# A change to a kernel

A Trainium2 kernel in raw Bass. Each change is traced through the code before it is run; then its result is given, and at the end why.

## The inputs

From the reference program:

~~~python
D_MODEL = 1024
BATCH = 1
SEQ = 512
DEPTH = 2
N_EVEN = (DEPTH + 1) // 2
N_ODD = DEPTH // 2
DN_ALPHA = (2 * DEPTH) ** 0.25
DN_BETA = (8 * DEPTH) ** -0.25
LN_EPS = 1e-5
RWKV_WIDTH = D_MODEL // 2
RWKV_HEAD_DIM = 64
RWKV_HEADS = RWKV_WIDTH // RWKV_HEAD_DIM
W_LORA = 64
A_LORA = 64
G_LORA = 128
RWKV_GN_EPS = 64e-5
RWKV_COLS = 3 * RWKV_WIDTH + W_LORA + A_LORA + G_LORA
RWKV_SPLITS = [RWKV_WIDTH, 2 * RWKV_WIDTH, 3 * RWKV_WIDTH, 3 * RWKV_WIDTH + W_LORA, 3 * RWKV_WIDTH + W_LORA + A_LORA]
LRU_WIDTH = D_MODEL // 2
LRU_BLOCKS = 8
LRU_BLOCK = LRU_WIDTH // LRU_BLOCKS
LRU_C = 8.0
LRU_CONV = 4
EVEN_IN = RWKV_COLS + 2 * LRU_WIDTH
EVEN_MIX = RWKV_WIDTH + LRU_WIDTH
CONF_WIDTH = D_MODEL // 2
CONF_CONV = 31
SSM_INNER = D_MODEL
SSM_HEAD_DIM = 64
SSM_HEADS = SSM_INNER // SSM_HEAD_DIM
SSM_GROUPS = 2
SSM_HEADS_PER_GROUP = SSM_HEADS // SSM_GROUPS
SSM_STATE = 128
SSM_CONV = 4
SSM_CHUNK = 128
SSM_XBC = SSM_INNER + 2 * SSM_GROUPS * SSM_STATE
N_MEM = 256
~~~

The reference program's inputs, by name, type and shape:

~~~text
x: float32 [1, 512, 1024]
mem: float32 [1, 256, 1024]
ev_w_in: float32 [1, 1024, 2816]
ev_mu: float32 [1, 1792]
ev_w0: float32 [1, 512]
ev_w2: float32 [1, 64, 512]
ev_a0: float32 [1, 512]
ev_a2: float32 [1, 64, 512]
ev_g2: float32 [1, 128, 512]
ev_k_k: float32 [1, 512]
ev_k_a: float32 [1, 512]
ev_r_k: float32 [1, 8, 64]
ev_gn_g: float32 [1, 512]
ev_gn_b: float32 [1, 512]
ev_lru_conv_w: float32 [1, 4, 512]
ev_lru_conv_b: float32 [1, 512]
ev_lru_wa: float32 [1, 8, 64, 64]
ev_lru_ba: float32 [1, 512]
ev_lru_wx: float32 [1, 8, 64, 64]
ev_lru_bx: float32 [1, 512]
ev_lru_lam: float32 [1, 512]
ev_w_out: float32 [1, 1024, 1024]
od_w_in: float32 [1, 1024, 3600]
od_cf_conv_w: float32 [1, 31, 512]
od_cf_conv_b: float32 [1, 512]
od_cf_ln_g: float32 [1, 512]
od_cf_ln_b: float32 [1, 512]
od_ssm_conv_w: float32 [1, 4, 1536]
od_ssm_conv_b: float32 [1, 1536]
od_dt_bias: float32 [1, 16]
od_a_log: float32 [1, 16]
od_d_skip: float32 [1, 16]
od_ssm_norm_g: float32 [1, 1024]
od_w_out: float32 [1, 1536, 1024]
xa_wq: float32 [2, 1024, 1024]
xa_wk: float32 [2, 1024, 1024]
xa_wv: float32 [2, 1024, 1024]
xa_wo: float32 [2, 1024, 1024]
ffn_w1: float32 [2, 1024, 4096]
ffn_w2: float32 [2, 4096, 1024]
ln_mix_g: float32 [2, 1024]
ln_mix_b: float32 [2, 1024]
ln_mem_g: float32 [2, 1024]
ln_mem_b: float32 [2, 1024]
ln_ffn_g: float32 [2, 1024]
ln_ffn_b: float32 [2, 1024]
~~~

## The kernel

This version passes the check below. Parts that the changes do not touch are left out, as marked.

~~~python
from collections import deque
from contextlib import ExitStack
import concourse.bass as bass
from concourse import mybir
F32 = mybir.dt.float32
F32R = mybir.dt.float32r
ALU = mybir.AluOpType
ACT = mybir.ActivationFunctionType
AX_X = mybir.AxisListType.X
P = 128
T = 512
D = 1024
KD = D // P
NT = T // P
MEM = 256
HALF = 512
CHUNK = 1024
W_SLOTS = 3
PAD = 4
PW = PAD + T
ALPHA = 4.0 ** 0.25
LN_EPS = 1e-5
GN_EPS = 64e-5
HEADS_XA = 4
D_FF = 4096
QUARTERS = 4
RC = 64
NRC = T // RC
RD = 64
SC = 128
NSC = T // SC
CONF_TAPS = 31
POOL_TAPS = 14
DVE_TAPS = CONF_TAPS - POOL_TAPS - 1
CP = 32
VARIANCE_ADDED = 5
ROWS_BY_POOL = {2: 2, 4: 7, 6: 10}
SQUARES_ADDED = {1: 8, 2: 11, 3: 12, 5: 13, 6: 14}
RUN_IN = 20
NEG_EXP_HALF = -0.6065306597126334
ORDER0 = [12, 13, 0, 1, 4, 5, 8, 9, 2, 3, 6, 7, 10, 11, 14, 15, 16, 17, 18, 19, 20, 21]
IN0 = [("in0_0", 2), ("in0_1", 4), ("in0_2", 4), ("in0_3", 2), ("in0_4", 2), ("in0_5", 2), ("in0_6", 2), ("in0_7", 4)]
PLACE0 = [(_name, _i) for _name, _count in IN0 for _i in range(_count)]
PLACE1 = [(("cgate", "cval")[_i % 2], _i // 2) for _i in range(8)] + [("dtin", 0)] + [("xbc", _i) for _i in range(12)] + \
    [("zin", _i) for _i in range(8)]
STREAM = []
for _l in range(2):
    STREAM += IN0 if _l == 0 else [("in1", 29)]
    STREAM += [(f"out{_l}", 8 if _l == 0 else 12),
               (f"k{_l}", 8), (f"v{_l}", 8), (f"q{_l}", 8), (f"wo{_l}", 8)]
    for _q in range(QUARTERS):
        STREAM += [(f"up{_l}_{_q}", 8), (f"down{_l}_{_q}", 8)]
FIRST = {}
_n = 0
for _name, _count in STREAM:
    FIRST[_name] = _n
    _n += _count
N_CHUNKS = _n
SOURCE = list(range(N_CHUNKS))
SOURCE[FIRST["in1"]:FIRST["in1"] + 8] = [FIRST["in1"] + _i for _i in (4, 0, 5, 1, 6, 2, 7, 3)]
VEC_TILES = [("mu", 14), ("w0", 4), ("a0", 4), ("kk", 4), ("ka", 4), ("rk", 4), ("gng", 4), ("gnb", 4),
             ("lcw", 16), ("lcb", 4), ("lba", 4), ("lbx", 4), ("lam", 4),
             ("ccw", CONF_TAPS * 4), ("ccb", 4), ("clg", 4), ("clb", 4),
             ("scw", 48), ("scb", 12), ("sng", 8), ("dsk", 8), ("lng", 48), ("lnb", 48), ("dtb", 1), ("alog", 1)]
VEC = {}
_n = 0
for _name, _count in VEC_TILES:
    VEC[_name] = _n
    _n += _count
N_VEC = _n
TILES = []
for _l in range(2):
    if _l == 0:
        TILES += [IN0[0], IN0[1], ("rdec0", 2), ("ra0", 2), IN0[2], ("rss0", 1), IN0[3], ("rnb0", 2), ("rbon0", 2), IN0[4],
                  IN0[5], ("rdec1", 2), ("ra1", 2), IN0[6], ("rss1", 1), ("in0_7", 2), ("rnb1", 2), ("in0_7", 2), ("rprod0", 8), ("rtok0", 8), ("rbon1", 2),
                  ("rw0", 2), ("rprod1", 8), ("rtok1", 8), ("lru", 8), ("rw1", 2)]
        for _v in range(1, 6):
            TILES += [(f"ryt0_{_v}", 1), (f"ryt1_{_v}", 1)]
            TILES += [(f"rz0_{_v}", 1), (f"rz1_{_v}", 1)]
        TILES += [("rgt0", 4), ("rgt1", 4), ("rg", 4), ("rat0", 4), ("rat1", 4)]
# ... lines 81 to 89 stand in the diff
            TILES += INSERTED.get(_i, []) + [(PLACE1[_i][0], 1)] + [("lnt0_2", 1)] * (_i == 1)
        TILES += [("csum", 1), ("yoff", 2), ("sbc0", 2), ("sbc1", 2)]
        for _h in range(8):
            TILES += [(f"sbc{_h + 2}", 2)] * (_h < 6) + [(f"sy{_h}", 1)]
            TILES += [("free csum", 0)] * (_h == 1) + [("free crb", 0)] * (_h == 4) + [("crb", 1)] * (_h == 2) + [("rsum", 1)] * (_h in (5, 7))
        TILES += [("out1", 4), ("rbc0", 1), ("free rsum", 0), ("rbc1", 1), ("free rsum", 1), ("turn", 4), ("out1", 4)]
    TILES += [(f"k{_l}", 8), (f"lnt{_l}_0", 6), (f"v{_l}", 2), (f"lnt{_l}_0", 2), (f"v{_l}", 2), (f"q{_l}", 6), (f"s{_l}", 2),
              (f"q{_l}", 1), (f"s{_l}", 2), (f"q{_l}", 1), (f"pt{_l}_0", 2), (f"s{_l}", 2), (f"pt{_l}_0", 2), (f"s{_l}", 2),
              (f"pv{_l}_0", 2), (f"pt{_l}_1", 2), (f"pv{_l}_0", 1), (f"pt{_l}_1", 2), (f"pv{_l}_0", 1), (f"pv{_l}_1", 4), (f"wo{_l}", 8),
              (f"lnt{_l}_1", 7)]
    for _q in range(QUARTERS):
        TILES += [(f"up{_l}_0", 2), (f"lnt{_l}_1", 1), (f"up{_l}_0", 6)] if _q == 0 else [(f"up{_l}_{_q}", 8)]
        TILES += [(f"down{_l}_{_q}", 8)]
    if _l == 0:
        TILES += [("lnt0_2", 7)]
TILES += [("gain", 4)]
BANK = {}
AFTER = {}
TILE_OWNER = []
_made = {}
_free = deque(range(8))
_last = [None] * 8
for _name, _count in TILES:
    if _name == "turn":
        _free.rotate(-_count)
        continue
    if _name in ("free cacc", "free rsum", "free csum", "free crb"):
        _free.append(BANK[_name[5:], _count])
        continue
    for _i in range(_made.get(_name, 0), _made.get(_name, 0) + _count):
        _b = _free.popleft()
        BANK[_name, _i] = _b
        AFTER[_name, _i] = _last[_b]
        _last[_b] = (_name, _i + 1)
        TILE_OWNER.append((_name, _i + 1))
        if _name not in ("cacc", "rsum", "csum", "crb"):
            _free.append(_b)
    _made[_name] = _made.get(_name, 0) + _count
TILES = [_tile for _tile in TILES if _tile[0] not in ("free cacc", "free rsum", "free csum", "free crb", "turn")]
FAMILY, BEFORE = {}, {}
_seen = {}
for _name, _count in TILES:
    _kind = _name.rstrip("0123456789_")
    FAMILY[_name] = _kind
    BEFORE.setdefault(_name, _seen.get(_kind, 0))
    _seen[_kind] = _seen.get(_kind, 0) + _count
GROUP = {"rdec": "rlora", "ra": "rlora", "rg": "rlora", "rgt": "rt", "rat": "rt",
         "cmean": "c", "csum": "c", "crb": "c"}
for _name in "rss rnb rbon rprod rtok rw lru ryt rz rback stok slast sxt sbt scb sst yoff sbc sy rbc".split():
    GROUP[_name] = _name
RELEASED = {("rst", 1): 3, ("rst", 2): 4, ("rst", 3): 7, ("rst", 4): 7,
            ("ro", 1): 3, ("ro", 2): 4, ("ro", 3): 7, ("ro", 4): 8}
MADE = {_kind: [] for _kind in GROUP.values()}
_n = 0
for _name, _i in TILE_OWNER:
    if FAMILY[_name] in GROUP:
        _n += 1
        MADE[GROUP[FAMILY[_name]]].append(_n)
def build(nc, x_tok, x_feat, mem_feat, weights, vectors, lora, lru_w, ln_rows, out):
    with ExitStack() as ctx:
        base = (nc.sbuf_base + 31) // 32 * 32
        place = {"at": base}
        def sb(name, shape, dt=F32, at=None):
            size = 4
            for n in shape[1:]:
                size *= n
            if at is None:
                at = place["at"]
                place["at"] = at + (size + 31) // 32 * 32
            return nc.alloc_sbuf_tensor_at(name, shape, dt, offset=at)
        w_raw = sb("w_raw", [P, W_SLOTS, CHUNK])
        w_hi = sb("w_hi", [P, W_SLOTS, CHUNK], F32R)
        w_lo = sb("w_lo", [P, W_SLOTS, CHUNK], F32R)
        h_at = place["at"]
        h = sb("h", [P, NT, D])
        act_at = place["at"]
        act_hi = sb("act_hi", [P, 12, T], F32R)
        act_lo = sb("act_lo", [P, 12, T], F32R)
        aux_at = place["at"]
        aux_hi = sb("aux_hi", [P, 8, T], F32R)
# ... lines 170 to 263 left out
        cacc = sb("cacc", [P, 4, T], at=after_p1 + 4 * (CP + T) * 4)
# ... lines 265 to 525 left out
        def _(pe):
# ... lines 527 to 935 left out
            def dt_tokens():
                pe.wait_ge(S("s_acum"), 1)
                for m in range(2):
                    o = take("stok", m)
# ... lines 940 to 942 left out
            def dt_last():
                o = take("slast", 0)
                pe.wait_ge(*out_sem("stok", 2))
                pe.matmul(o[:, 0:64], lastrow[:], stm[:, 1].rearrange("p c h -> p (c h)"), start=True, stop=True)\
                    .then_inc(S("mixer_mm"), 1)
            def values_to_tokens(c):
                pe.wait_ge(S("s_conv"), 8)
                for q in range(2):
                    o = take("sxt", 2 * c + q)
# ... lines 952 to 985 left out
            def channel_mean():
                o = take("cmean", 0)
                for j in range(4):
                    pe.wait_ge(S("cacc_out"), j + 1)
                    last = pe.matmul(o[:], ones[:], cacc[:, j], start=(j == 0), stop=(j == 3))
# ... lines 991 to 1141 left out
        def _(act):
# ... lines 1143 to 1414 left out
                values_hi(0, 2, 3)
                probs_hi(1, 2, 4)
                values_hi(0, 3, 4)
                values_hi(1, 0, 4)
                for i in range(7):
                    (chunk if i < 6 else ahead)(f"wo{l}", i)
                ln_std(3 * l + 1)
                split(FIRST[f"up{l}_0"] + 2)
                for k in range(KD):
                    feature_hi(l, 1, k)
            def mlp(l):
                for q in range(QUARTERS):
                    for i in range(8):
                        chunk(f"up{l}_{q}", i)
                        n = 8 * q + i
                        done(act.activation(stage[:, n % 2], bank(f"up{l}_{q}", i)[:], ACT.Relu), "up_out")
                        act.wait_ge(*of(f"up{l}_{q}", "_sq", i + 1))
                        done(act.activation(aux_hi[:, i], stage[:, 2 + n % 2], ACT.Copy), "up_hi")
                    for i in range(8 if q < 3 else 7):
                        (chunk if i < 6 or q < 3 else ahead)(f"down{l}_{q}", i)
                ln_std(3 * l + 2)
                if l == 0:
                    split(FIRST["in1"] + 2)
            for i in range(8):
                (chunk if i < 7 else ahead)("out0", i)
                if i == 2:
                    memory_in(0)
                if i == 4:
                    memory(0)
            attention(0)
            mlp(0)
            for k in range(KD):
                feature_hi(0, 2, k)
            def conf_product(n):
                j, k = divmod(n, POOL_TAPS)
                src = cu[:, j, CP - (CONF_TAPS - 1) + k:CP - (CONF_TAPS - 1) + k + T]
                added = (POOL_TAPS - 1) * j + k
                if k == 0:
                    act.wait_ge(S("cval_out"), j + 1)
                    if j >= 2:
                        act.wait_ge(S("cacc_out"), j - 1)
                    done(act.activation(cacc2[:, j % 2], src, ACT.Copy, scale=V("ccw", j)), "c_prod")
                else:
                    if added > 2:
                        act.wait_ge(S("pool_add"), added - 2)
                    done(act.activation(cprod[:, added % 2], src, ACT.Copy, scale=V("ccw", 4 * k + j)), "c_prod")
            def conf_first(j):
                act.wait_ge(S("cval_out"), j + 1)
                act.wait_ge(*out_sem(*AFTER["cacc", j]))
                at = CP - (CONF_TAPS - 1) + POOL_TAPS
                done(act.activation(bank("cacc", j)[:], cu[:, j, at:at + T], ACT.Identity, bias=V("ccb", j),
                                    scale=V("ccw", 4 * POOL_TAPS + j)), "c_first")
            def ssd_first(m):
                if m >= 2:
                    act.wait_ge(S("s_conv"), m - 1)
                done(act.activation(sconv[:, m % 2], bank("xbc", m)[:], ACT.Identity, bias=V("scb", m),
                                    scale=V("scw", 36 + m)), "s_first")
            def head_row(hp):
                if hp >= 3:
                    act.wait_ge(*made("sbc", 2 * hp - 4))
                else:
                    act.wait_ge(S("masks"), 2)
                for q in range(2):
                    hd = 2 * hp + q
                    done(act.activation(head_sums[hp % 3][:, q], to_sums[:], ACT.Copy, scale=heads16[0:HK, hd:hd + 1]),
                         "s_head")
            def ssd_gate(m):
                act.wait_ge(S("xbc_out"), m + 1)
                done(act.activation(p1[:, XS + m, PAD:PW], sconv[:, m % 2], ACT.Silu), "s_conv")
            for i in range(29):
                chunk("in1", i)
                stg, n = PLACE1[i]
                if stg == "cgate":
                    done(act.activation(p1[:, 4 + n, PAD:PW], bank(stg, n)[:], ACT.Sigmoid), "cgate_out")
                elif stg == "dtin":
                    done(act.activation(p1[0:16, DT, PAD:PW], bank(stg, n)[0:16], ACT.Identity,
                                        bias=vec[0:16, VEC["dtb"]:VEC["dtb"] + 1]), "dtin_out")
                elif stg == "xbc":
                    ssd_first(n)
                elif stg == "zin":
# ... lines 1495 to 1502 stand in the diff
                if i == 8:
                    ahead("in1", 9)
                    raw = p1[0:16, DT, PAD:PW]
                    step(act.activation(sdt[:, 0], raw, ACT.Abs))
                    step(act.activation(sdt[:, 0], sdt[:, 0], ACT.Exp, scale=-1.0))
                    step(act.activation(small[0:16, 200:201], vec[0:16, VEC["alog"]:VEC["alog"] + 1], ACT.Exp))
                    done(act.activation(sdt[:, 0], sdt[:, 0], ACT.Ln, bias=1.0), "s_sums")
                if i == 12:
                    act.wait_ge(S("s_acum"), 1)
                    done(act.activation(sums_hi[:], sdt[:, 1], ACT.Copy), "s_sums")
                if i == 22:
                    act.wait_ge(S("s_alo"), 1)
                    step(act.activation(to_sums[0:16], sums_hi[:].bitcast(F32), ACT.Copy))
                    step(act.activation(from_sums[64:80], sums_hi[:].bitcast(F32), ACT.Copy))
                    done(act.activation(from_sums[96:112], to_sums[32:48], ACT.Copy), "s_sums")
                if 10 <= i < 22:
                    ssd_gate(i - 10)
                if i == 17:
                    act.wait_ge(*made("slast", 1))
                    done(act.activation(stm[:, 3], bank("slast", 0)[:, 0:64].rearrange("p (c h) -> p c h", c=NSC),
                                        ACT.Copy), "slast_out")
                if i == 22:
                    act.wait_ge(S("s_dte"), 1)
                    step(act.activation(stm[:, 2], stm[:, 2], ACT.Exp))
                    step(act.activation(stm[:, 3], stm[:, 3], ACT.Exp))
                    done(act.activation(small[:, GROWTH:GROWTH + 64], stm[:, 1].rearrange("p c h -> p (c h)"), ACT.Exp),
                         "s_dtee")
                if i == 23:
                    for q in range(2):
                        act.wait_ge(*made("sbt", q + 1))
                        done(act.activation(bt[:, 2 * q:2 * q + 2].rearrange("p c n -> p (c n)"), bank("sbt", q)[:],
                                            ACT.Copy), "sbt_out")
                if i == 25:
                    act.wait_ge(S("cacc_out"), 4)
                    for g in range(2):
                        act.wait_ge(*made("scb", g + 1))
                        done(act.activation(cbt[:, g], bank("scb", g)[:], ACT.Copy), "scb_out")
                    for g in range(2):
                        act.wait_ge(*made("sst", g + 1))
                        done(act.activation(prev[:, 0, g * HALF:g * HALF + HALF], bank("sst", g)[:], ACT.Copy), "sst_out")
                if i == 26:
                    head_row(0)
                    head_row(1)
                    ahead("in1", 27)
                    for j in range(4):
                        act.wait_ge(S("c_cent"), j + 1)
                        done(act.activation(csq[:, j], cacc[:, j], ACT.Square), "c_sq")
            split(FIRST["out1"] + W_SLOTS)
            def decays(hp):
                for m in range(2):
                    act.wait_ge(*made("sbc", 2 * hp + m + 1))
                    if hp >= 2:
                        act.wait_ge(*made("sy", hp - 1))
                    dst = mts[:, 2 * (hp % 2):2 * (hp % 2) + 2, 256 * m:256 * m + 256]
                    done(act.activation(dst.rearrange("p q (c l) -> p c q l", c=2),
                                        bank(f"sbc{hp}", m)[:].rearrange("p (c q l) -> p c q l", c=2, q=2), ACT.Exp),
                         "sbc_out")
            def mix_hi(first, last):
                for i in range(first, last):
                    act.wait_ge(S("mix_f1"), i - 3)
                    done(act.activation(act_hi[:, i], p1[:, YT1[i], PAD:PW], ACT.Copy), "mix_hi")
            def root(g):
                act.wait_ge(S("rsum_mm"), g + 1)
                at = RROOT + 4 * g
                done(act.activation(small[:, at:at + 4], bank("rsum", g)[:, 0:4], ACT.Sqrt, bias=eps[:, 0:1],
                                    scale=1.0 / 512), "rsum_out")
            decays(0)
            decays(1)
            head_row(3)
            act.wait_ge(*made("c", 2))
            done(act.activation(small[:, CROOT:CROOT + 4], bank("csum", 0)[:, 0:4], ACT.Sqrt, bias=eps[:, 0:1],
                                scale=1.0 / 512), "csum_out")
            def conf_gate(j):
                act.wait_ge(S("crb_out"), 1)
                step(act.activation(cacc[:, j], cacc[:, j], ACT.Silu, bias=V("clb", j), scale=V("clg", j)))
                done(act.activation(act_hi[:, j], cacc[:, j], ACT.Copy), "conf_hi")
            for hp in range(8):
                if hp < 6:
                    decays(hp + 2)
                if hp in (1, 3):
# ... lines 1583 to 1605 left out
        def _(dve):
# ... lines 1607 to 2000 left out
                        row_max(0)
                        row_max(1)
                    if i == 6:
                        inverse_sums(0, 2)
                        row_max(2)
                        row_max(3)
                inverse_sums(2, 4)
                probs_lo(0, 0, 2)
                row_max(4)
                row_max(5)
                row_max(6)
                inverse_sums(4, 5)
                probs_lo(0, 2, 4)
                inverse_sums(5, 6)
                row_max(7)
                inverse_sums(6, 7)
                split(FIRST[f"wo{l}"] + W_SLOTS)
                inverse_sums(7, 8)
                values_lo(0, 0, 2)
                probs_lo(1, 0, 2)
                values_lo(0, 2, 3)
                probs_lo(1, 2, 4)
                values_lo(0, 3, 4)
                values_lo(1, 0, 4)
                for half in range(2):
                    for i in range(4 - half):
                        (chunk if i < 3 - half else ahead)(f"wo{l}", 4 * half + i)
                        if half == 0:
                            scale_rows(3 * l, i)
                            shift_rows(3 * l, i)
                    residual(f"wo{l}", half, True, 3 * l + 1)
                for k in range(KD):
                    feature_lo(l, 1, k)
            def mlp(l):
                for q in range(QUARTERS):
                    for i in range(8):
                        chunk(f"up{l}_{q}", i)
                        n = 8 * q + i
                        dve.wait_ge(*of(f"up{l}_{q}", "_out", i + 1))
                        done(tt(stage[:, 2 + n % 2], stage[:, n % 2], stage[:, n % 2], MUL), "up_sq")
                        dve.wait_ge(*of(f"up{l}_{q}", "_hi", i + 1))
                        done(tt(aux_lo[:, i], stage[:, 2 + n % 2], f(aux_hi[:, i]), SUB), "up_lo")
                    for half in range(2):
                        at_end = half if q == QUARTERS - 1 else 0
                        for i in range(4 - at_end):
                            (chunk if i < 3 - at_end else ahead)(f"down{l}_{q}", 4 * half + i)
                            if q == 0 and half == 0:
                                scale_rows(3 * l + 1, i)
                                shift_rows(3 * l + 1, i)
                        residual(f"down{l}_{q}", half, q == 0, 3 * l + 2 if q == QUARTERS - 1 else None)
            dve.wait_ge(S("h_moved"), 16)
            for half in range(2):
                for i in range(4):
                    (chunk if i < 3 else ahead)("out0", 4 * half + i)
                    if half and i == 0:
                        memory(0)
                residual("out0", half, True, 0)
            attention(0)
            mlp(0)
            for k in range(KD):
                feature_lo(0, 2, k)
            def conf_taps(first, last):
                for n in range(first, last):
                    j, k = divmod(n, DVE_TAPS)
                    k += POOL_TAPS + 1
                    at = CP - (CONF_TAPS - 1) + k
                    acc = bank("cacc", j)[:]
                    dve.wait_ge(S("c_first"), j + 1)
                    step(stt(acc, cu[:, j, at:at + T], V("ccw", 4 * k + j), acc, MUL, ADD))
            def conf_sum(j):
                dve.wait_ge(S("pool_add"), (POOL_TAPS - 1) * (j + 1))
                done(tt(cacc[:, j], bank("cacc", j)[:], cacc2[:, j % 2], ADD), "cacc_out")
            def ssd_conv(m):
                x_, d_ = bank("xbc", m), sconv[:, m % 2]
                dve.wait_ge(S("s_first"), m + 1)
                for k in range(1, 4):
                    ins = stt(d_[:, k:T], x_[:, 0:T - k], V("scw", 12 * (3 - k) + m), d_[:, k:T], MUL, ADD)
                    if k < 3:
                        step(ins)
                    else:
# ... lines 2081 to 2087 stand in the diff
                for q in range(2):
                    dve.wait_ge(*made("sxt", 2 * c + q + 1))
                    done(tt(by_head(xdt(c)[:, q * HALF:q * HALF + HALF]), by_head(bank("sxt", 2 * c + q)[:]),
                            bc(stm[:, 0, c, 8 * q:8 * q + 8], 64), MUL), "sxt_out")
            def next_state(c):
                for g in range(2):
                    dve.wait_ge(*out_sem("sst", 2 * c - 2 + g + 1))
                    cols = slice(g * HALF, g * HALF + HALF)
                    nxt = by_head(prev[:, c, cols])
                    step(tt(nxt, by_head(prev[:, c - 1, cols]), bc(stm[:, 3, c, 8 * g:8 * g + 8], 64), MUL))
                    dve.wait_ge(*made("sst", 2 * c + g + 1))
                    done(tt(nxt, nxt, by_head(bank("sst", 2 * c + g)[:]), ADD), "sst_out")
            def grown(c):
                dve.wait_ge(S("h_moved"), 32)
                for g in range(2):
                    dve.wait_ge(*made("yoff", 2 * c - 2 + g + 1))
                    done(tt(by_head(yoff[:, c - 1, g * HALF:g * HALF + HALF]), by_head(bank("yoff", 2 * c - 2 + g)[:]),
                            bc(done_of(GROWTH, c)[:, 8 * g:8 * g + 8], 64), MUL), "yoff_out")
            counts["sst_out"] = 2
            step(dve.memset(cu[:, :, 0:CP], 0.0))
            for i in range(29):
                if i < 10:
                    split(FIRST["in1"] + i + W_SLOTS)
                if i < 4:
                    scale_rows(2, i)
                    shift_rows(2, i)
                if 2 <= i < 10 and i % 2 == 0:
                    j = i // 2 - 1
                    dve.wait_ge(S("cgate_out"), j + 1)
                    dve.wait_ge(S("chunk_done"), FIRST["in1"] + i)
                    done(tt(cu[:, j, CP:CP + T], bank("cval", j)[:], p1[:, 4 + j, PAD:PW], MUL), "cval_out")
                if 10 <= i < 22:
                    ssd_conv(i - 10)
                if 20 <= i < 24:
                    values(i - 20)
                if i >= 10:
                    split(FIRST["in1"] + i + W_SLOTS)
                if i:
                    conf_taps(taps_by(i - 1), taps_by(i))
                if i in (10, 14, 20, 25):
                    conf_sum((10, 14, 20, 25).index(i))
                if i == 10:
                    dve.wait_ge(S("s_sums"), 1)
                    dve.wait_ge(S("masks"), 2)
                    raw = p1[0:16, DT, PAD:PW]
                    step(stt(sdt[:, 0], raw, 0.0, sdt[:, 0], ALU.max, ADD))
                    step(dve.tensor_scalar(raw, sdt[:, 0], small[0:16, 200:201], -1.0, MUL, MUL))
                    done(dve.tensor_tensor_scan(sdt[:, 1], m_scan[0:16], raw, 0.0, MUL, ADD), "s_acum")
                if i == 15:
                    for m in range(2):
                        dve.wait_ge(*made("stok", m + 1))
                        done(dve.tensor_copy(stm[:, m].rearrange("p c h -> p (c h)"), bank("stok", m)[:, 0:64]),
                             "stok_out")
                if i == 16:
                    dve.wait_ge(S("masks"), 4)
                    dve.wait_ge(S("s_sums"), 2)
                    done(tt(to_sums[32:48], sdt[:, 1], f(sums_hi[:]), SUB), "s_alo")
                if i == 18:
                    dve.wait_ge(S("slast_out"), 1)
                    done(tt(stm[:, 2], stm[:, 3], stm[:, 1], SUB), "s_dte")
                if i == 26:
                    next_state(1)
                    grown(1)
                if i == 27:
                    next_state(2)
                    dve.wait_ge(*made("c", 1))
                    for j in range(4):
                        ins = stt(cacc[:, j], bank("cmean", 0)[:], -1.0 / 512, cacc[:, j], MUL, ADD)
                        done(ins, "c_cent")
                    done(dve.tensor_copy(small[:, 255:256], small[:, 254:255]), "cmean_out")
                if i == 28:
                    grown(2)
            split(FIRST["out1"] + W_SLOTS)
            grown(3)
            def scores(hp):
                for n in (2 * hp, 2 * hp + 1):
                    dve.wait_ge(S("sbc_out"), 2 * hp + 2)
                    done(tt(mt(n), mt(n), cbt[:, hp // 4], MUL), "s_mt")
            def rstd(g):
                dve.wait_ge(S("rsum_out"), g + 1)
# ... lines 2168 to 2179 left out
            def conf_lo(j):
                dve.wait_ge(S("conf_hi"), j + 1)
                done(tt(act_lo[:, j], cacc[:, j], f(act_hi[:, j]), SUB), "mix_lo")
            def conf_norm(first, last):
                dve.wait_ge(*made("c", 3))
                for j in range(first, last):
                    step(tt(cacc[:, j], cacc[:, j], bank("crb", 0)[:], MUL))
# ... lines 2187 to 2294 left out
~~~

## The check

Each version is built for the chip and then run in the instruction-level simulator with its race detector on. The run must end, and the outputs must be finite and agree with the reference within bounds. A version can fail by a data race, a semaphore race, a deadlock, NaN or inf, wrong values, a read of memory that it has not written, or a refusal by the build. The simulator fills memory that was never written with NaN and refuses most reads of bytes that still belong to an earlier tile.

## Change 1, to the kernel above

~~~diff
--- before.py
+++ after.py
@@ -81,9 +81,9 @@
         TILES += [("rst", 4), ("ro", 4)]
         TILES += [("out0", 4), ("rback", 4), ("turn", 4), ("out0", 4)]
     else:
-        INSERTED = {2: [("cacc", 1)], 5: [("cacc", 1)], 8: [("cacc", 1)], 14: [("cacc", 1)],
-                    12: [("free cacc", 0)], 15: [("stok", 2)], 16: [("free cacc", 1)], 18: [("slast", 1)],
-                    20: [("sxt", 2)], 21: [("free cacc", 2), ("sxt", 2)], 22: [("sxt", 2)], 23: [("sxt", 2)],
+        INSERTED = {2: [("cacc", 1)], 5: [("cacc", 1)], 10: [("cacc", 1)],
+                    12: [("free cacc", 0)], 15: [("free cacc", 1), ("stok", 2)], 18: [("slast", 1)],
+                    20: [("cacc", 1), ("sxt", 2)], 21: [("free cacc", 2), ("sxt", 2)], 22: [("sxt", 2)], 23: [("sxt", 2)],
                     24: [("sbt", 2), ("scb", 2)], 25: [("sst", 2)], 26: [("free cacc", 3), ("sst", 2), ("yoff", 2)],
                     27: [("sst", 2), ("cmean", 1)], 28: [("yoff", 2)]}
         for _i in range(29):
@@ -1495,8 +1495,8 @@
                     done(act.activation(p1[:, ZS + n, PAD:PW], bank(stg, n)[:], ACT.Silu), "zin_out")
                 if i == 3:
                     act.wait_ge(S("h_ready"), NT * 3)
-                if i in (3, 5, 8, 14):
-                    conf_first((3, 5, 8, 14).index(i))
+                if i in (3, 5, 10, 20):
+                    conf_first((3, 5, 10, 20).index(i))
                 if i >= 3:
                     for n in range(3 * (i - 3), min(3 * (i - 2), 4 * POOL_TAPS)):
                         conf_product(n)
@@ -2081,7 +2081,7 @@
                         done(ins, "xbc_out")
             def taps_by(i):
                 at = [0, 0, 0, 3, 8, 13, 18, 22, 26, 29, 30, 31, 32]
-                return at[i] if i < 13 else min(32 + 2 * (i - 12), 50) if i < 22 else min(50 + 4 * (i - 21), 4 * DVE_TAPS)
+                return at[i] if i < 13 else min(32 + 2 * (i - 12), 3 * DVE_TAPS) if i < 22 else min(45 + 4 * (i - 21), 4 * DVE_TAPS)
             def by_head(ap):
                 return ap.rearrange("p (h v) -> p h v", v=64)
             def values(c):
~~~

### Trace

1. Hunk by hunk.
 - Hunk 1 (`INSERTED`): `cacc` 2 moves from 8 to 10, `cacc` 3 from 14 to 20, and the free of `cacc` 1 from 16 to 15, ahead of `stok`. It alters the PSUM bank map and `AFTER`.
 - Hunk 2 (ScalarE): `conf_first(2)` and `conf_first(3)` move from i = 8, 14 to 10, 20. It touches `c_first`.
 - Hunk 3 (VectorE): `taps_by` changes its caps for i ≥ 13. It touches the `cacc` banks that the taps update.

2. Hunk 1, banks. `DVE_TAPS` is 31-14-1 = 16, so each j owns 16 taps and there are 64 in all. Does `cacc` 3 at i = 20 wait on something stuck? With `cacc` 2 held, seven banks rotate. The free of `cacc` 1 puts its bank last at 15. Then come `stok`0, `stok`1, xbc(15), xbc(16), xbc(17) and `slast` on the six ahead of it. xbc(18) gets `cacc` 1's bank, xbc(19) gets `stok`0's, and `cacc` 3 gets `stok`1's. `AFTER["cacc", 3]` is `("stok", 2)`, drained by VectorE at i = 15 with `"stok_out"`. No cycle appears there.

3. Is the bank freed at 15 drained? xbc(18) must wait for `cacc_out` 2, from `conf_sum(1)` at VectorE i = 14. Taps by then are 32+2·2 = 36, past 32, so j = 1 is complete. That closes.

4. Hunk 2. Tap n = 32 (j = 2) first runs at i = 13, since `taps_by(12)` = 32, and waits `c_first` 3, posted at ScalarE i = 10. Tap n = 48 first runs at i = 22 and waits `c_first` 4, posted at ScalarE i = 20. The ScalarE wait `cacc_out` j-1 in `conf_product` is for 1 at i = 12 and 2 at i = 17, supplied by VectorE at 10 and 14. No hang is seen.

5. Hunk 3, by hand. i = 13: 34. i = 14: 36. i = 20: min(48, 48) = 48. i = 21: 48. i = 22: 45+4 = 49. i = 23: 53. i = 24: 57. i = 25: 45+16 = 61. i = 26: min(65, 64) = 64.

6. Do the sums find their taps done? `if i in (10, 14, 20, 25):` needs 16, 32, 48, 64. The counts are 30, 36, 48, 61. The last falls short: at i = 25, `conf_sum(3)` reads `bank("cacc", 3)` with taps 61, 62, 63 missing and posts `cacc_out` 4. The old formula gave min(66, 64) = 64 there. So `cacc[:, 3]` lacks three of 31 taps, for 128 channels. No printed line repeats the sum.

7. The late taps still execute. At i = 26, after `split`, `conf_taps(61, 64)` does three `stt` updates reading and writing `bank("cacc", 3)`, after the release `cacc_out` 4. Who takes that bank? `("free cacc", 3)` at 26 appends it behind seven others. The next tiles are sst2, sst3, yoff0, yoff1, zin(26), sst4, sst5: seven. The eighth is `("cmean", 1)`, so `cmean` sits in that very bank, with `AFTER` = `("cacc", 4)`.

8. Does anything order `channel_mean` after the late taps? Its printed waits are `take` and `S("cacc_out"), j + 1`, at most 4, already posted by `conf_sum(3)`. The seven tiles before it reuse banks of sbt1, scb0, scb1, zin(24), sst0, sst1 and zin(25), which ScalarE drains at i ≤ 25 (`scb_out`, `sst_out` 1 and 2). Weight splits for in1 chunk 26 came at VectorE i = 24. No printed wait needs VectorE progress past `conf_sum(3)`. Parts of the PE program are left out and not guessed at.

9. TensorE writes that bank while VectorE may still be reading and writing it. The Trainium skill's PSUM page states that two engines on one bank × quadrant are not arbitrated and must be guarded by semaphore. `dve.wait_ge(*made("c", 1))` guards only the later read, at i = 27.

10. Weighing. Two results follow from the same three late taps. The incomplete sum is certain on every schedule, but it shows only when outputs are compared. The unordered access to `cacc` 3's bank by the taps and by the `cmean` matmul exists however the timing falls, and the race detector would meet it during the run. The forecast is a data race first, with wrong values as the likely outcome if a left-out wait orders the matmul.

Verdict before the run: it fails with a data race (chance of passing: 3 in 100).

### Result

The version failed with a data race.

~~~text
PsumBankConflict: PSUM bank conflict (core 0): PE WRITE(bank0) and the earlier DVE WRITE(bank0) both use PSUM bank 0, partitions 0-31, and nothing orders them: the earlier instruction is DVE instruction #766 and engine PE is only synchronized with DVE instructions through #763.
Prior Instruction I-15826 : DVE TensorScalarPtr wait:S[c_first]>=4 out=[dt.float32@bank0_set:[[512, 128], [1, 512]]] in=[dt.float32@cu_94_set+1663:[[2176, 128], [1, 512]], dt.float32@vec_63_set+193:[[384, 128], [1, 1]], dt.float32@bank0_set:[[512, 128], [1, 512]]] op0=AluOpType.mult reverse0=False op1=AluOpType.add reverse1=False apply_transpose=False is_tensor_scalar_addr=False is_scalar_tensor_tensor=True is_tensor_tensor_scan=False negate_second_output=False  update:S[dve_step]++1
Current Instruction I-7383 :  PE Matmult wait:S[cacc_out]>=1 out=[dt.float32@bank0_set:[[512, 128], [1, 512]]] in=[dt.float32@cacc_95_set:[[2048, 128], [1, 512]], dt.float32@ones_65_set:[[128, 128], [1, 128]]] start_tensor_calc=True stop_tensor_calc=False tile_size=(128, 128) tile_position=(0, 0) 
~~~

## Trying a fix

Steps 6 to 9 found this: DVE #764 to #766 are taps 61 to 63, after `conf_sum(3)` at #763; the PE matmul into bank0 is `cmean`. `taps_by(25)` must reach 64, so base 45 must be 48, the value the preceding cap reaches.

~~~diff
--- before.py
+++ after.py
@@ -2082,5 +2082,5 @@
             def taps_by(i):
                 at = [0, 0, 0, 3, 8, 13, 18, 22, 26, 29, 30, 31, 32]
-                return at[i] if i < 13 else min(32 + 2 * (i - 12), 3 * DVE_TAPS) if i < 22 else min(45 + 4 * (i - 21), 4 * DVE_TAPS)
+                return at[i] if i < 13 else min(32 + 2 * (i - 12), 3 * DVE_TAPS) if i < 22 else min(48 + 4 * (i - 21), 4 * DVE_TAPS)
             def by_head(ap):
                 return ap.rearrange("p (h v) -> p h v", v=64)
~~~

The counts become 52, 56, 60 and 64 at i = 22 to 25, so `conf_sum(3)` follows every tap and `cacc_out` 4 orders them before `cmean`. Tap 48 still first runs at i = 22, after `c_first` 4 can be posted at ScalarE i = 20. The risk left is the new bank rotation meeting a left-out TensorE wait; the printed releases show no cycle, so a pass is likely. Chance of passing: 90 in 100.

The patched version passed the check.

The run confirms that base 48 closes the reported conflict; a chip did not run the patched version. The patch cures the fault and keeps all three hunks' moves; only the late finish of the last taps goes. "DVE #764 to #766 are taps 61 to 63" is false: offset 1663 = 3·544 + 31 gives k = 29, so #766 is tap 62. Placing `conf_sum(3)` at #763 guessed at left-out lines. "So base 45 must be 48" is too strict: any base from 48 up brings `taps_by(25)` to 64, as the old 50 did.

## Why change 1 failed

The deciding rule is the checker's, as printed: two engines use one PSUM bank "and nothing orders them". A release orders only the work issued before it; taps issued later get no order from it against the bank's next owner, and here no other wait gave them one. Before the change, `min(50 + 4 * (i - 21), 4 * DVE_TAPS)` had reached 64 by trip 25, so every tap preceded the release.

A chip would be harmed (not run): the incomplete sum is certain from the code, and the Trainium skill's PSUM page says a TensorE write meeting a VectorE access on one bank and quadrant is not arbitrated, and reads or writes go wrong.

The trace in hindsight. Steps 5 to 7 hold and decided it. Step 8 rested partly on left-out PE lines and said so; the result settles that no hidden wait orders the matmul after the tap that the message reports. The second fault named, the sum short of three taps, is absent from the patched version, where the count at trip 25 is 48 + 16 = 64. The passing run also bears out the conclusions of steps 2 to 4: the moved `cacc` slots and `conf_first` calls, together with the patch, cause no failure in the simulator.

To carry over. When a schedule of accumulation steps is re-cut by formula, recount the cumulative steps at each trip where the result is read and its bank released. Any step left for a later trip both misses the sum and touches a PSUM bank that may have a new owner.
